# A change to a kernel

A Trainium2 kernel in raw Bass. Each change is traced through the code before it is run; then its result is given, and at the end why.

## The inputs

From the reference program:

~~~python
D_MODEL = 1024
BATCH = 1
SEQ = 512
DEPTH = 2
MEM_LEN = 256
EPS = 1e-6
ATTN_HEADS = 4
ATTN_HEAD_DIM = 64
ATTN_WIDTH = ATTN_HEADS * ATTN_HEAD_DIM
DILATED_PATTERNS = ((128, 1), (512, 4), (2048, 16))
WINDOW_BLOCK = 128
ROPE_THETA = 500000.0
ROPE_DIM = ATTN_HEAD_DIM // 4
CONV_GROUPS = 4
CONV_WIDTH = D_MODEL // 4
CONV_K = 3
GDN_HEADS = 4
GDN_HEAD_DIM = 128
GDN_WIDTH = GDN_HEADS * GDN_HEAD_DIM
GDN_CONV_K = 4
GDN_CHUNK = 64
MIX_WIDTH = ATTN_WIDTH + CONV_WIDTH + GDN_WIDTH
IN_SPLITS = (ATTN_WIDTH, ATTN_WIDTH, ATTN_WIDTH,
             CONV_WIDTH, CONV_WIDTH, CONV_WIDTH,
             GDN_WIDTH, GDN_WIDTH, GDN_WIDTH, GDN_HEADS, GDN_HEADS, GDN_WIDTH)
IN_WIDTH = 3 * ATTN_WIDTH + 3 * CONV_WIDTH + 4 * GDN_WIDTH + 2 * GDN_HEADS
XATTN_HEADS = 4
XATTN_HEAD_DIM = D_MODEL // XATTN_HEADS
XATTN_WIDTH = XATTN_HEADS * XATTN_HEAD_DIM
FFN_HIDDEN = -(-8 * D_MODEL // (3 * 256)) * 256
GRID_W = 64
CTX_LEN = 256
HEAD_DIM = 64
ROPE_THETA_2 = 10000.0
def setup_inputs(seed=0):
    out = dict(first_inputs(seed))
    for name, value in second_inputs(seed + 1).items():
        if name != "x":
            out[name + "_2"] = value
    return out
def setup_inputs(seed=0):
    import zlib
    import numpy as np
    out = dict(_drawn_inputs(seed))
    spreads = {}
    factors = {'gdn_norm': 3.819,
     'norm_xattn_pre': 2.991,
     'norm_xattn_post': 2.98,
     'norm_ffn_pre': 2.729,
     'norm_ffn_post': 3.915,
     'ctx_2': 8.0,
     'c_ctx_2': 3.63,
     'mod_b_2': 8.0,
     'norm_g_2': 8.0,
     'a_q_gain_2': 8.0,
     'a_k_gain_2': 8.0,
     'b_sink_2': 8.0,
     'c_dw_b_2': 60.599,
     'c_ln_g_2': 32.172,
     'c_ln_b_2': 64.0,
     'd_rpb_2': 169.419}
    for name, (base, spread) in spreads.items():
        noise = np.random.default_rng([zlib.crc32(name.encode()), seed]).standard_normal(out[name].shape)
        drawn = base * np.exp(spread * noise) if base else spread * noise
        out[name] = __import__('jax').numpy.asarray(drawn.astype(out[name].dtype))
    for name, factor in factors.items():
        out[name] = (out[name] * factor).astype(out[name].dtype)
    return out
~~~

## The kernel

This version passes the check below. Parts that the changes do not touch are left out, as marked.

~~~python
from contextlib import ExitStack
import numpy as np
import concourse.bass as bass
from concourse import mybir
P = 128
D = 1024
KC = D // P
S = 512
TT = S // P
M = 256
MT = M // P
DEPTH = 2
EPS = 1e-6
AH, AD = 4, 64
GH, GD = 4, 128
GK = 4
CK = 3
XH, XD = 4, 256
FH = 2816
FC = FH // P
ROPE_HALF = 8
NEG = -1.0e30
# ... lines 23 to 28 stand in the diff
QG = 2 * P
BANKS = 8
MOD_RAW = 4
SPLITS = np.cumsum([0, 256, 256, 256, 256, 256, 256, 512, 512, 512, 4, 4, 512]).tolist()
AQ, AK, AV, CB, CG, CX, GQ, GKK, GV, GA, GB, GG, _END = SPLITS
EVEN = np.cumsum([0, 512, 128, 128, 512, 512, 128, 128, 512]).tolist()
def in_jobs():
    jobs = []
    for h in range(GH):
        jobs += [(f"gk{h}", GKK + P * h, P), (f"gq{h}", GQ + P * h, P), (f"gv{h}", GV + P * h, P)]
    jobs.insert(3, ("ab", GA, 2 * GH))
    for c in range(2):
        jobs += [(f"aq{c}", AQ + P * c, P), (f"ak{c}", AK + P * c, P), (f"av{c}", AV + P * c, P)]
    for c in range(2):
        jobs += [(f"cg{c}", CG + P * c, P), (f"cx{c}", CX + P * c, P), (f"cb{c}", CB + P * c, P)]
    jobs += [(f"gg{h}", GG + P * h, P) for h in range(GH)]
    return jobs
def even_jobs():
    names = ["ak", "bk", "av", "bv"]
    at = {"aq": EVEN[0], "ak": EVEN[1], "av": EVEN[2], "ag": EVEN[3],
          "bq": EVEN[4], "bk": EVEN[5], "bv": EVEN[6], "bg": EVEN[7]}
    jobs = [(n, at[n], P) for n in names]
    for n in ("aq", "bq", "ag", "bg"):
        jobs += [(f"{n}{c}", at[n] + P * c, P) for c in range(4)]
    return jobs
def odd_jobs():
    names = ["cv", "cl", "cg", "dq", "dk", "dv", "dg"]
    at = {n: 512 * i for i, n in enumerate(names)}
    jobs = []
    for c in range(4):
        jobs += [(f"cv{c}", at["cv"] + P * c, P, False), (f"cl{c}", at["cl"] + P * c, P, False)]
    for n in ("dk", "dv", "dq", "cg", "dg"):
        jobs += [(f"{n}{c}", at[n] + P * c, P, n in ("dk", "dv")) for c in range(4)]
    return jobs
def weight_chunks():
    out = []
    for l in range(DEPTH):
        out += [("w_in", l, c0, n) for _, c0, n in in_jobs()]
        out += [("w_out", l, P * c, P) for c in range(KC)]
        out += [("w_xkv", l, P * c, P) for c in range(2 * KC)]
        out += [("w_xq", l, P * c, P) for c in range(KC)]
        out += [("w_xo", l, P * c, P) for c in range(KC)]
        for j in range(FC):
            out += [("w_gate_up", l, P * j, P), ("w_gate_up", l, FH + P * j, P)]
        out += [("w_down", l, P * c, P) for c in range(KC)]
    out += [("ev_w_in_2", 0, c0, n) for _, c0, n in even_jobs()]
    out += [("ev_w_out_2", 0, P * c, P) for c in range(KC)]
    out += [("od_w_in_2", 0, c0, n) for _, c0, n, _ in odd_jobs()]
    out += [("od_w_out_2", 0, P * c, P) for c in range(KC)]
    return out
def weight_tiles():
    return sum(FC if name == "w_down" else KC for name, *_ in weight_chunks()) // KC
def packed_weights(inputs):
    blocks = []
    for name, l, c0, n in weight_chunks():
        w = inputs[name][l][:, c0:c0 + n]
        if n < P:
            w = np.pad(w, ((0, 0), (0, P - n)))
        blocks.append(w.reshape(-1, P, P))
    blocks = np.concatenate(blocks)
    tiles = blocks.reshape(-1, KC, P, P).transpose(0, 2, 1, 3)
    return np.ascontiguousarray(tiles.reshape(-1, P, KC * P))
class Columns:
    def __init__(self):
        self.at, self.n = {}, 0
    def add(self, name, width):
        self.at[name] = (self.n, width)
        self.n += width
    def __getitem__(self, name):
        return self.at[name]
def param_columns():
    c = Columns()
    for l in range(DEPTH):
        for name in ("mix_pre", "mix_post", "mem", "x_pre", "x_post", "f_pre", "f_post"):
            c.add(f"{name}{l}", KC)
        c.add(f"conv_short{l}", 2 * CK)
        c.add(f"conv_gdn{l}", 12 * GK)
        c.add(f"gdn_norm{l}", 1)
        c.add(f"dt_bias{l}", GH)
        c.add(f"a_log{l}", GH)
# ... lines 109 to 217 left out
    def __init__(self, known=None):
        self.known = known
        self.marks, self.count, self.jobs, self.tiles = {}, {}, {}, 0
        self.uses, self.next_bank, self.held = [0] * BANKS, 0, set()
        self.tiles_by = {}
        self.sem = None
    def mark(self, event, name, value):
        assert event not in self.marks, event
        self.marks[event] = name, value
    def done(self, name, *key, by=1):
        self.count[name] = self.count.get(name, 0) + by
        self.mark((name, *key), name, self.count[name])
        return self.sem(name), by
    def loaded(self, name, *key):
        return self.done(name, *key, by=16)
    def when(self, *event):
        name, value = self.known.marks[event] if self.known else ("start", 1)
        if name == "bank_free":
            n, use = self.known.jobs[value]
            name, value = f"bank_free{n}", use + 1
        return self.sem(name), value
    def claim(self, pe, banks, *key, hold=False):
        n = self.next_bank
        while n in self.held:
            n = (n + 1) % BANKS
        self.next_bank = (n + 1) % BANKS
        assert key not in self.jobs, key
        self.jobs[key] = n, self.uses[n]
        if self.uses[n]:
            pe.wait_ge(self.sem(f"bank_free{n}"), self.uses[n])
        self.uses[n] += 1
        if hold:
            self.held.add(n)
        return banks[n]
    def release(self, *key):
        self.held.discard(self.jobs[key][0])
    def filled(self, *key):
        return self.done("bank_filled", *key)
    def bank(self, eng, banks, *key):
        eng.wait_ge(*self.when("bank_filled", *key))
        return banks[self.known.jobs[key][0] if self.known else 0]
    def freed(self, *key, also=None):
        n = self.known.jobs[key][0] if self.known else 0
        if also:
            self.mark(also, "bank_free", key)
        return self.sem(f"bank_free{n}"), 1
    def tile_used(self, *key):
        self.tiles += 1
        if key:
            self.mark(("bank_filled", *key), "w_used", self.tiles)
        return self.sem("w_used"), 1
def build(nc, dram, out, book):
    f32, f32r, i32 = mybir.dt.float32, mybir.dt.float32r, mybir.dt.int32
    ALU, ACT, AX = mybir.AluOpType, mybir.ActivationFunctionType, mybir.AxisListType
    done, loaded, when = book.done, book.loaded, book.when
    pc, cc = param_columns(), const_columns()
    ctx = ExitStack()
    sems = {}
    def sem(name):
        if name not in sems:
            sems[name] = ctx.enter_context(nc.semaphore(name))
        return sems[name]
    book.sem = sem
    def sb(stack, name, shape, dt=f32):
        return stack.enter_context(nc.sbuf_tensor(name, shape, dt))
    with ctx:
        hT = sb(ctx, "hT", [P, KC, S])
        w_raw = sb(ctx, "w_raw", [P, RAW, KC * P])
        w_hi = sb(ctx, "w_hi", [P, SPLIT, KC * P], f32r)
        w_lo = sb(ctx, "w_lo", [P, SPLIT, KC * P], f32r)
        par = sb(ctx, "par", [P, pc.n])
        con = sb(ctx, "con", [P, cc.n])
        rope_t = sb(ctx, "rope_t", [P, 2, S])
        rstd = sb(ctx, "rstd", [P, S])
        mod = sb(ctx, "mod", [P, DEPTH, 3 * KC, 2])
        ctx_spread = sb(ctx, "ctx_spread", [P, M])
        mod_gain = sb(ctx, "mod_gain", [P, 2, KC])
        col = sb(ctx, "col", [P, 256])
        with ExitStack() as a1:
            a_hi = sb(a1, "a_hi", [P, KC, S], f32r)
# ... lines 298 to 304 stand in the diff
        with ExitStack() as a5:
            mod_raw = sb(a5, "mod_raw", [P, MOD_RAW, D])
            mod_cond = sb(a5, "mod_cond", [P, 2, D])
            mod_part = sb(a5, "mod_part", [P, 2, D])
        with ExitStack() as a2:
            x_inv = sb(a2, "x_inv", [P, TT, S])
            xt_inv = sb(a2, "xt_inv", [P, TT, S])
# ... lines 312 to 327 stand in the diff
            with ExitStack() as u1a:
                a_qk = sb(u1a, "a_qk", [P, 4, S])
                a_v = sb(u1a, "a_v", [P, 2, S])
                cv_in = sb(u1a, "cv_in", [P, 3, S])
                a_vt = sb(u1a, "a_vt", [P, TT, AH * AD])
                s_buf = sb(u1a, "s_buf", [P, 6, S])
                p_t = sb(u1a, "p_t", [P, TT, S])
                cmask = sb(u1a, "cmask", [P, S])
                pad = sb(u1a, "pad", [P, 2, S + 8])
                acc = sb(u1a, "acc", [P, 2, S])
                pos = sb(u1a, "pos", [P, S], i32)
                ab = sb(u1a, "ab", [8, S])
            with ExitStack() as u1b:
                attn_t = sb(u1b, "attn_t", [P, TT, S])
                k_dec = sb(u1b, "k_dec", [P, TT, S])
                v_beta = sb(u1b, "v_beta", [P, TT, S])
                dec = sb(u1b, "dec", [P, TT, S])
                state = sb(u1b, "state", [P, 2, S])
                yv = sb(u1b, "yv", [P, 4, S])
                o_t = sb(u1b, "o_t", [P, GH, S])
            with ExitStack() as u1c:
                y_mix = sb(u1c, "y_mix", [P, KC, S])
        with ExitStack() as u2:
            xq = sb(u2, "xq", [P, KC, S])
            xk = sb(u2, "xk", [P, KC, M])
            xv = sb(u2, "xv", [P, KC, M])
            y_x = sb(u2, "y_x", [P, KC, S])
            m_in = sb(u2, "m_in", [P, KC, M])
            m_hi = sb(u2, "m_hi", [P, KC, M], f32r)
            m_lo = sb(u2, "m_lo", [P, KC, M], f32r)
            xvt = sb(u2, "xvt", [P, MT, D])
            x_s = sb(u2, "x_s", [P, 3, M])
            x_pt = sb(u2, "x_pt", [P, MT, S])
        with ExitStack() as u3:
            f_hi = sb(u3, "f_hi", [P, FC, S], f32r)
            f_lo = sb(u3, "f_lo", [P, FC, S], f32r)
            ctx_sq = sb(u3, "ctx_sq", [P, KC, M])
        with ExitStack() as u4:
            cT = sb(u4, "cT", [P, KC, M])
            with ExitStack() as u5:
                e_q = sb(u5, "e_q", [P, 2 * CC, S + M])
                e_kd = sb(u5, "e_kd", [P, 4, S + M])
                e_vt = sb(u5, "e_vt", [P, 6, 2 * P])
                bmask = sb(u5, "bmask", [P, 3 * P])
                e_t = sb(u5, "e_t", [P, 2, S + M])
                with ExitStack() as u5a:
                    e_s = sb(u5a, "e_s", [P, 6, S + M])
                    e_pt = sb(u5a, "e_pt", [P, 2, 6, QG])
                    e_gate_u = sb(u5a, "e_gate_u", [P, 3, S + M])
                with ExitStack() as u5b:
                    e_raw = sb(u5b, "e_raw", [P, 4, S + M])
        with ExitStack() as u7:
            d_s = sb(u7, "d_s", [P, 6, S + M])
            d_pt = sb(u7, "d_pt", [P, 2, 6, QG])
            with ExitStack() as u6:
                d_k = sb(u6, "d_k", [P, CC, S + M])
                d_vt = sb(u6, "d_vt", [P, 6, 4 * P])
                d_q = sb(u6, "d_q", [P, CC, S])
                d_g = sb(u6, "d_g", [P, CC, S])
                c_g = sb(u6, "c_g", [P, CC, S])
                c_y = sb(u6, "c_y", [P, CC, S])
                with ExitStack() as u6a:
                    c_u = sb(u6a, "c_u", [P, CC, S + CT - 1])
                with ExitStack() as u6b:
                    d_bias2 = sb(u6b, "d_bias2", [P, 2, 15 * GW])
        with ExitStack() as u8:
            sb(u8, "context", [P, KC * M])
            d_v = sb(u8, "d_v", [P, CC, S + M])
        banks = [ctx.enter_context(nc.psum_tensor(f"bank{i}", [P, 512], f32)) for i in range(BANKS)]
        def C(name, a=0, b=None):
            at, w = cc[name]
            return con[:, at + a:at + (w if b is None else b)]
        def G(name, c):
            return par[:, pc[name][0] + c:pc[name][0] + c + 1]
        def head(ap, h):
            return ap[:, P * h:P * h + P]
        ones, ident = C("ones"), C("ident")
        filled, freed = book.filled, book.freed
        def claim(pe, *key, hold=False):
            return book.claim(pe, banks, *key, hold=hold)
# ... lines 408 to 410 left out
        next_tile = {"hi": 0, "lo": 0}
# ... lines 412 to 421 left out
            for t in range(next_tile["hi"], min(upto, tiles)):
# ... lines 423 to 426 left out
                next_tile["hi"] = t + 1
# ... lines 428 to 441 left out
        def product_steps(pe, key, inputs, kc=KC, width=P, need=None):
# ... lines 443 to 513 left out
        def pre_norm_act(act, key, gain, src, hi, n, sources, before_rms=(), after=None):
# ... lines 515 to 523 left out
        def squares_act(act, key, src, n, wait=None, after=None):
# ... lines 525 to 539 left out
        def sum_squares_dve(dve, key, n, after=None, count=KC):
# ... lines 541 to 554 left out
        def column_rows_pe(pe, out, columns, diagonal):
            for t, column in enumerate(columns):
# ... lines 557 to 563 left out
        def pre_norm_dve(dve, key, gain, src, hi, lo, n, before_rms=()):
# ... lines 565 to 572 left out
        def post_norm_act(act, key, y, after=None, rms=True):
# ... lines 574 to 706 left out
        def attention_dve(dve, key, units, s, before=None, between=None):
# ... lines 708 to 1531 left out
        def mod_high_act(act, i, part, first=0, last=KC):
            p, _, sl, n, w = part
            for c in range(first, last):
                act.wait_ge(*when("scaled", i, p, c))
                act.activation(b_hi[:, c, sl], mod_tmp(i)[:, c % 2, sl], ACT.Identity, bias=mod[:, i, c, w:w + 1])\
# ... lines 1537 to 1541 left out
        def mod_chunks_dve(dve, i, part, first=0, last=KC):
# ... lines 1543 to 1545 left out
            for c in range(first, last + 1):
# ... lines 1547 to 1554 left out
                if c > first:
                    e = c - 1
                    dve.wait_ge(*when("hi", i, p, e))
                    dve.scalar_tensor_tensor(out=b_lo[:, e, sl], in0=t[:, e % 2, sl],
                                             scalar=mod[:, i, e, w:w + 1], in1=b_hi[:, e, sl].bitcast(f32),
                                             op0=ALU.add, op1=ALU.subtract).then_inc(*done("shifted_in", i, p, e))
        def both(name, columns=0):
            return [(f"{name}/lat", b_hi, b_lo, S), (f"{name}/ctx", b_hi[:, :, S:], b_lo[:, :, S:], M + columns)]
# ... lines 1563 to 1567 left out
        def even_high_in_act(act, c):
            act.wait_ge(*when("mod_gain", 0, 0))
            act.wait_ge(*when("h", "f_post", DEPTH - 1, c))
            act.activation(b_hi[:, c, LAT], hT[:, c, :], ACT.Copy, scale=mod_gain[:, 0, c:c + 1])\
               .then_inc(*done("e_hi", c))
        def even_low_in_dve(dve, c):
            dve.wait_ge(*when("e_hi", c))
            dve.scalar_tensor_tensor(out=b_lo[:, c, LAT], in0=hT[:, c, :], scalar=mod_gain[:, 0, c:c + 1],
                                     in1=b_hi[:, c, LAT].bitcast(f32), op0=ALU.mult, op1=ALU.subtract)\
               .then_inc(*done("e_lo", c))
        def even_begin_act(act):
# ... lines 1579 to 1581 left out
            act.activation(b_hi[:, :, SHIFT], mod[:, 0, 0:KC, :], ACT.Copy).then_inc(*done("shift_hi"))
# ... lines 1583 to 1589 left out
        def even_begin_dve(dve, y):
# ... lines 1591 to 1603 left out
            dve.tensor_tensor(b_lo[:, :, SHIFT], mod[:, 0, 0:KC, :], b_hi[:, :, SHIFT].bitcast(f32), ALU.subtract)\
# ... lines 1605 to 1826 left out
        def even_high_act(act, c):
            act.wait_ge(*when("e_gated", c))
            split_act(act, e_q[:, c, :], c, ("e_mix",), n=S + M, hi=b_hi[:, :, :S + M])
# ... lines 1830 to 1843 left out
        def even_gate_dve(dve):
# ... lines 1845 to 1850 left out
            def low(c):
                split_dve(dve, e_q[:, c, :], c, ("e_mix",), n=S + M, hi=b_hi, lo=b_lo)
# ... lines 1853 to 2126 left out
        def odd_high_act(act, c):
            act.wait_ge(*when("odd_gated", c))
            split_act(act, odd_value(c), c, ("d_mix",), hi=b_hi)
# ... lines 2130 to 2146 left out
        def odd_out_dve(dve):
# ... lines 2148 to 2151 left out
            def low(c):
                split_dve(dve, odd_value(c), c, ("d_mix",), hi=b_hi, lo=b_lo)
# ... lines 2154 to 2162 left out
        def second_pe(pe):
# ... lines 2164 to 2186 left out
            group_tiles_pe(pe, [(1, 0), (1, 1)], [("d_y", b_hi, b_lo, S)], inputs_ready(("d_mix",)))
            for c in range(2, KC):
                product(pe, (1, c), [("d_y", b_hi, b_lo, S)])
# ... lines 2190 to 2708 left out
    inputs = {k: np.asarray(v) for k, v in inputs.items()}
# ... lines 2710 to 2723 left out
~~~

## The check

Each version is built for the chip and then run in the instruction-level simulator with its race detector on. The run must end, and the outputs must be finite and agree with the reference within bounds. A version can fail by a data race, a semaphore race, a deadlock, NaN or inf, wrong values, a read of memory that it has not written, or a refusal by the build. The simulator fills memory that was never written with NaN and refuses most reads of bytes that still belong to an earlier tile.

## Change 1, to the kernel above

~~~diff
--- before.py
+++ after.py
@@ -23,6 +23,7 @@
 QH = 8
 CC = 4
 CT = 31
+BW = 784
 NROW = 8
 GW = 64
 RAW, SPLIT = 3, 3
@@ -298,7 +299,7 @@
             a_lo = sb(a1, "a_lo", [P, KC, S], f32r)
             tmp = sb(a1, "tmp", [P, KC, S])
             with ExitStack() as a1n:
-                sb(a1n, "columns", [P, KC * 4])
+                sb(a1n, "columns", [P, KC * BW * 2 - KC * S * 3])
                 sq = sb(a1n, "sq", [P, 2, S])
                 sqacc = sb(a1n, "sqacc", [P, S])
                 spread = sb(a1n, "spread", [P, S])
@@ -312,16 +313,16 @@
             at_mat = sb(a2, "at_mat", [P, TT, S])
             rel_t = sb(a2, "rel_t", [P, TT, S])
         with ExitStack() as a3:
-            b_hi = sb(a3, "b_hi", [P, KC, S + M + 2], f32r)
-            b_lo = sb(a3, "b_lo", [P, KC, S + M + 2], f32r)
+            b_hi = sb(a3, "b_hi", [P, KC, BW], f32r)
+            b_lo = sb(a3, "b_lo", [P, KC, BW], f32r)
             e_gate_a = sb(a3, "e_gate_a", [P, 2, S + M])
         with ExitStack() as a4:
-            sb(a4, "inputs", [P, KC * (S + M + 2) * 2])
+            sb(a4, "inputs", [P, KC * BW * 2])
             d_bias = sb(a4, "d_bias", [P, 2, 15 * GW])
             col_mask = sb(a4, "col_mask", [P, GW])
         top = ExitStack()
         ctx.enter_context(top)
-        sb(top, "region_a", [P, KC * (S + M + 2) * 2 + KC * M])
+        sb(top, "region_a", [P, KC * BW * 2 + KC * M])
         with ExitStack() as u1:
             g_qkv = sb(u1, "g_qkv", [P, 12, S])
             g_gate = sb(u1, "g_gate", [P, GH, S])
~~~

### Trace

1. The hunks:
 - New constant `BW = 784`.
 - Pad `columns` in `a1n`: `KC * 4` becomes `KC * BW * 2 - KC * S * 3`.
 - Rows of `b_hi` and `b_lo` go from 770 to 784 elements, and `inputs` follows them.
 - `region_a` becomes `KC * BW * 2 + KC * M`.
 No semaphore, PSUM bank, instruction or loop changes.

2. Pad arithmetic, in 4-byte elements per partition. `a_hi`, `a_lo` and `tmp` take 3 * 4096 = 12288. The old pad of 32 ended at 12320 = 8 * 770 * 2. The new pad is 12544 - 12288 = 256 and ends at 12544 = 8 * 784 * 2. So `sq` still starts where `b_lo` ends. It is positive, hence a legal shape.

3. Does every overlay fit in `region_a`, now 12544 + 2048 = 14592?
 - `a1n`: 12544 + 1024 + 512 + 512 = 14592, exact.
 - `a3`: 12544 + 2 * 768 = 14080.
 - `a4`: 12544 + 1920 + 64 = 14528.
 - `a2` as printed: 4 * 2048 = 8192. `a5`: 4096 + 2048 + 2048 = 8192.
 All fit, so `g_qkv` and the other tiles above `region_a` are not overlapped.

4. Do the tiles behind the pair keep their mutual overlaps? `sq`, `e_gate_a` and `d_bias` all start at 12544, as all three started at 12320. `sqacc` stays 1024 beyond that base. Those aliases are unchanged, and all of `b_lo` remains below them.

5. New overlaps inside the pair: `b_lo` now starts at 6272, and `tmp` at 8192 in chunks of 512. `even_low_in_dve` writes `b_lo[:, c, LAT]` after `e_hi`, whose producer waits on `when("h", "f_post", DEPTH - 1, c)`. Can this write reach a `tmp` chunk above c? Taking LAT as the 512 latent columns, matching `hT[:, c, :]`:
 - c = 0: 6272 to 6784, below `tmp`.
 - c = 2: 7840 to 8352, chunk 0.
 - c = 3: 8624 to 9136, chunks 0 and 1.
 - c = 4: 9408 to 9920, chunks 2 and 3.
 - c = 5: 10192 to 10704, chunks 3 and 4.
 - c = 6: 10976 to 11488, chunks 5 and 6.
 - c = 7: 11760 to 12272, chunks 6 and 7.
 No write reaches above its own c. In the old layout c = 7 covered 11550 to 12062, again chunks 6 and 7. If `tmp` holds the last post-norm source, the chunk wait still covers it; that source line is left out.

6. `b_hi` writes: `even_high_in_act` at c = 7 covers 5488 to 6000, formerly 5390 to 5902. Both lie in `a_lo` chunks 2 and 3 (5120 to 6144). At c = 5 the new range is 3920 to 4432 and the old 3850 to 4362; both straddle `a_hi` chunk 7 and `a_lo` chunk 0. The `f_post` wait comes after FFN products, downstream of the normalized inputs.

7. Context columns: row 7 of `b_lo` spans 11760 to 12544, its context part 12272 to 12528. It formerly spanned 12062 to 12318. The new range meets the end of `tmp` chunk 7 (12272 to 12288) and the pad; the old one met chunk 7 and the pad too. It stays out of `sq`.

8. Does a wider row let an unwritten column be read? `both` passes `b_hi[:, :, S:]`, now 272 wide instead of 258, with count `M + columns`. With `columns=0` the count was already 256 against 258, so the count had to bound the operand. The odd products pass whole `b_hi` with count S against 770. `split_act` gets whole `b_hi` for a 512-wide value in `odd_high_act`, and `split_dve` gets whole rows with `n=S + M`; both must cut by count. `even_high_act` cuts to `:S + M` itself. Columns 770 to 783 have no printed reader.

9. `b_hi[:, :, SHIFT]` pairs with `mod[:, 0, 0:KC, :]`, two wide. The definition of `SHIFT` is left out. A two-column slice with explicit ends stays legal; no printed line shows an open end for `SHIFT`.

10. Legality: row pitch 3136 bytes is a multiple of 4, as the Trainium skill's SBUF page requires for starts of 4-byte elements. dtypes and engines are unchanged. Matmul operands keep their counts and unit inner step.

11. Space: growth is 224 elements, 896 bytes. The fixed tiles without `par` and `con` take 15472, and `region_a` brings this to 30064. The largest branch is `u5a`: 14720 + 9984 = 24704. The sum is 54768 elements, 219072 bytes, leaving 10304 bytes below 224 KiB for `par` and `con`. Their widths are left out, so the total cannot be formed. The Trainium skill's 208 KiB after scratch was already exceeded by the passing version (218176 bytes before those two), so that reserve does not bind in full here.

12. The riskiest new access is the shifted `b_lo` write over `tmp`, closed by the `f_post` chunk wait with the ranges of step 5. What remains is the space for unseen constants and an unseen `SHIFT`. The forecast is that the padded layout passes.

Verdict before the run: it passes the check (chance of passing: 86 in 100).

### Result

The version passed the check. It also gave the right result on a Trainium2 chip.

## Why change 1 passed

A near version failed with a data race:

~~~text
RaceCondition: Single-core race (core 0)
WRITE(b_lo) without proper synchronization with prior op WRITE(sq) which is Activation instruction #1215, but this WRITE is only synchronized with Activation instructions through #1214.
Prior Instruction I-17852 : ACT Activation out=[dt.float32@sq_set:[[1024, 128], [1, 512]]] in=[dt.float32@hT_set:[[4096, 128], [1, 512]], 0, 1, 0] func=ActivationFunctionType.Square  update:S[sq]++1
[cut]
~~~

From that version to this one:

~~~diff
--- before.py
+++ after.py
@@ -300,5 +300,5 @@
             tmp = sb(a1, "tmp", [P, KC, S])
             with ExitStack() as a1n:
-                sb(a1n, "columns", [P, KC * 4])
+                sb(a1n, "columns", [P, KC * BW * 2 - KC * S * 3])
                 sq = sb(a1n, "sq", [P, 2, S])
                 sqacc = sb(a1n, "sqacc", [P, S])
~~~

The place most easily broken is the boundary between `b_lo` and `sq`, since both overlay one region. Each row of `b_lo` is now 784 elements, so `b_lo` covers 6272 to 12544. `a_hi`, `a_lo` and `tmp` end at 12288. The line `sb(a1n, "columns", [P, KC * BW * 2 - KC * S * 3])` adds 256, so `sq` starts at 12544, exactly where `b_lo` ends.

The near version kept `[P, KC * 4]`, a pad of 32 that fitted rows of 770: 12288 + 32 = 12320 = 8 * 770 * 2. With rows of 784, slot 0 of `sq` covers 12320 to 12832 and shares 224 elements with row 7 of `b_lo`, columns 560 to 783. The message names that pair: a `WRITE(b_lo)` ordered with Activation only through #1214, against the `Square` write of `sq`, #1215. The latent columns of row 7 end at 12272 if `LAT` is the first 512, so the `b_lo` write is likely one of context or shift columns; the message does not name its instruction.

The deciding rule comes from the message: overlapping writes by two engines need an ordering. The kernel before the change had none to spare there either; disjoint addresses protected it, and the new pad restores them.

The trace in hindsight. The forecast was right. Steps 2, 4 and 7 decided it: `sq` begins at 12544 and row 7 of `b_lo` ends there. The overlay ranges, the `region_a` total of 14592 and the sum of 219072 bytes recount correctly. Step 12 ranks the `b_lo` write over `tmp` as riskiest, while the near run failed at `sq`; step 7 had closed that place with "It stays out of `sq`". Steps 5, 6, 8 and 9 lean on left-out lines: the source held in `tmp`, the FFN products, the counts in the helpers, and `LAT` and `SHIFT`. Step 11 lacked the widths of `par` and `con`. The build settles the space doubt, and the passing run settles the checker's view of the moved accesses and slices.

To carry over. When the row pitch of an overlaid tile grows, recompute each hand-sized pad that places another phase's tiles behind it, and compare the end address of the last row with the first address after the pad.
